# A change to a kernel

A Trainium2 kernel in raw Bass. Each change is traced through the code before it is run; then its result is given, and at the end why.

## The inputs

From the reference program:

~~~python
D_MODEL = 1024
BATCH = 1
SEQ = 512
DEPTH = 2
N_A = DEPTH // 2
N_B = DEPTH - N_A
DIFF_HEADS = 8
DIFF_HEAD_DIM = 64
DIFF_V_DIM = 2 * DIFF_HEAD_DIM
DIFF_QK_WIDTH = DIFF_HEADS * 2 * DIFF_HEAD_DIM
DIFF_V_WIDTH = DIFF_HEADS * DIFF_V_DIM
MLA_HEADS = 8
MLA_NOPE = 128
MLA_ROPE = 64
MLA_V = 128
Q_LORA = 384
KV_LORA = 256
D_FF = 4 * D_MODEL
ROPE_THETA = 10000.0
EPS = 1e-6
SUBLN_EPS = 1e-5
Q_BLOCK = 128
DEPTH_2 = 1
HEAD_DIM = 64
MIX_WIDTH = D_MODEL
GROUP_WIDTH = MIX_WIDTH // 4
CONV_WIDTH = 3
POOL_WINDOWS = (2, 4, 8, 16)
POOL_GROUP = GROUP_WIDTH // len(POOL_WINDOWS)
DSA_HEADS = GROUP_WIDTH // HEAD_DIM
IDX_HEADS = 8
IDX_DIM = 64
DSA_TOPK_MAX = 256
MOBA_HEADS = GROUP_WIDTH // HEAD_DIM
MOBA_BLOCK = 256
MOBA_TOPB_MAX = 3
REL_BUCKETS = 32
REL_MAX_DIST = 128
N_ATTN_HEADS = DSA_HEADS + MOBA_HEADS
D_FF_2 = -(-8 * D_MODEL // (3 * 256)) * 256
PLE_DIM = 256
MOBA_Q_BLOCK = 64
RMS_EPS = 1e-6
IN_COLS = sum(SPLIT_SIZES)
_drawn_inputs = setup_inputs
def setup_inputs(seed=0):
    out = dict(first_inputs(seed))
    for name, value in second_inputs(seed + 1).items():
        if name != "x":
            out[name + "_2"] = value
    return out
def setup_inputs(seed=0):
    import zlib
    import numpy as np
    out = dict(_drawn_inputs(seed))
    spreads = {}
    factors = {'lambda_q2': 8.0,
     'kv_in_norm_g': 7.063,
     'kv_norm_g': 7.062,
     'q_norm_g': 8.0,
     'pool_scale_2': 2.68,
     'g_ple_2': 23.573}
    for name, (base, spread) in spreads.items():
        noise = np.random.default_rng([zlib.crc32(name.encode()), seed]).standard_normal(out[name].shape)
        drawn = base * np.exp(spread * noise) if base else spread * noise
        out[name] = __import__('jax').numpy.asarray(drawn.astype(out[name].dtype))
    for name, factor in factors.items():
        out[name] = (out[name] * factor).astype(out[name].dtype)
    return out
~~~

## The kernel

This version passes the check below. Parts that the changes do not touch are left out, as marked.

~~~python
from contextlib import ExitStack
import numpy as np
import concourse.bass as bass
from concourse import mybir
F32 = mybir.dt.float32
F32R = mybir.dt.float32r
BF16 = mybir.dt.bfloat16
ALU = mybir.AluOpType
ACT = mybir.ActivationFunctionType
AX = mybir.AxisListType
P = 128
S = 512
QT = S // P
D = 1024
KD = D // P
CHUNK = 2048
HEADS = 8
# ... lines 18 to 41 left out
C, T = {}, {}
# ... lines 43 to 45 left out
        C[name], T[name] = c, t
# ... lines 47 to 65 left out
IDX_HEADS, TOPK = 8, 128
# ... lines 67 to 78 left out
FIRST, SECOND = slice(0, KD // 2 * 256), slice(KD // 2 * 256, KD * 256)
HALVES = (slice(0, S // 2), slice(S // 2, S))
RES_DVE, RES_POOL = (0, 3, 5, 7), (1, 2, 4, 6)
AHEAD = {1: (0, 1), 3: (2,), 4: (3,)}
POOL_GROUPS = ((0, slice(0, 64), 0, 2), (0, slice(64, 128), 1, 4), (1, slice(0, 64), 2, 8), (1, slice(64, 128), 3, 16))
# ... lines 84 to 87 left out
    pair, par = jb // 2, jb % 2
# ... lines 89 to 91 left out
T_JOB = [[_t_job(j, i) for i in range(QT)] for j in range(8)]
# ... lines 93 to 99 left out
POOL_LO = (C["w_in2"], C["att2"] + 2)
MIX_PAIR, MIX_POOL, MIX_CONV = (0, 1, 2, 6), (3, 4), (5, 7)
NB_HEAD = (4, 5, 6, 7, 0, 1, 2, 3)
OFF = [P * i * (i + 1) // 2 for i in range(QT)]
# ... lines 104 to 109 stand in the diff
        def sem(name):
            return ctx.enter_context(nc.semaphore(name))
        base = [(nc.sbuf_base + 31) // 32 * 32]
        top = nc.sbuf_usable_end
# ... lines 114 to 122 left out
        raw = [sb(f"raw{s}", [P, CHUNK]) for s in range(2)]
        whi = [sb(f"whi{s}", [P, CHUNK], F32R) for s in range(2)]
        wlo = [sb(f"wlo{s}", [P, CHUNK], F32R) for s in range(2)]
        xa_at = base[0]
        xa_hi, xa_lo = sb("xa_hi", [P, KD, S], F32R), sb("xa_lo", [P, KD, S], F32R)
        xb_at = base[0]
        xb = sb("xb", [P, KD, 2, S], F32R)
        xb_hi, xb_lo = xb[:, :, 0, :], xb[:, :, 1, :]
# ... lines 131 to 150 left out
        gsub = sb("gsub", [P, 1])
# ... lines 152 to 155 left out
        G = base[0]
        K = 1024
        qk_raw = [at(f"qk_raw{j}", [P, 2, 2, S], F32, xb_at + (16 + 8 * j) * K) for j in range(2)]
        v_tok = at("v_tok", [P, QT, D], F32, G)
        stage = [at(f"stage{s}", [P, 2, S], F32, G + (16 + 4 * s) * K) for s in range(2)]
        probs = [at(f"probs{s}", [P, 2, ROWLEN], F32, G + (24 + 10 * s) * K) for s in range(2)]
        pT = [at(f"pT{s}", [P, ROWLEN], F32, G + (44 + 5 * s) * K) for s in range(2)]
        o_raw = [at(f"o_raw{s}", [P, QT, P], F32, G + (54 + 2 * s) * K) for s in range(2)]
# ... lines 164 to 225 left out
        qr_hi = [at(f"qr_hi{j}", [P, S], F32R, xa_at + o * K) for j, o in enumerate((24, 26, 12, 28))]
        qr_lo = at("qr_lo", [P, 4, S], F32R, G + 16 * K)
        ckv = at("ckv", [P, 2, S], F32, G + 36 * K)
        ckv_hi, ckv_lo = (at(n, [P, 2, S], F32R, G + 40 * K + 4 * K * j) for j, n in enumerate(("ckv_hi", "ckv_lo")))
        cq_raw = at("cq_raw", [P, 3, S], F32, G + 48 * K)
        cq_hi, cq_lo = (at(n, [P, 3, S], F32R, G + 54 * K + 6 * K * j) for j, n in enumerate(("cq_hi", "cq_lo")))
        mla_probs = [at(f"mla_probs{s}", [P, ROWLEN], F32, G + 38 * K + 5 * K * s) for s in range(2)]
        mla_pT = [at(f"mla_pT{s}", [P, QT, S], F32, G + 48 * K + 8 * K * s) for s in range(2)]
        u_tmp = at("u_tmp", [P, 2, S], F32, G)
        u_sq = at("u_sq", [P, 2, S], F32, G + 4 * K)
        assert G + 66 * K <= top, (G, top)
# ... lines 237 to 243 stand in the diff
        tile_done = sem("tile_done")
        bank_free = [sem(f"bank_free{b}") for b in range(4)]
        first_full = sem("first_full")
        first_hi = sem("first_hi")
        first_lo = sem("first_lo")
# ... lines 249 to 254 stand in the diff
        gain_loaded = sem("gain_loaded")
        buckets_loaded = sem("buckets_loaded")
        dve_const = sem("dve_const")
# ... lines 258 to 275 left out
        score_free = [sem(f"score_free{c}") for c in range(2)]
# ... lines 277 to 287 left out
        a_done = sem("a_done")
        pn_done = sem("pn_done")
        tr_done = sem("tr_done")
        ptc_done = sem("ptc_done")
# ... lines 292 to 329 left out
        def gains_of(name):
            return lambda k: g(name, k)
# ... lines 332 to 337 left out
        X = dict(qkv=0, diff_o=8, mlp0=16, dkv=24, dq=32, ckv=40, cq=42, mla_o=45, mlp1=53, w_in=61, mix=69, p=77, ffn=79, ple=87)
# ... lines 339 to 347 left out
        def _(sp):
            def load(c, slot):
                if not isinstance(c, int) or c >= 2:
                    sp.wait_ge(wlo_done, c - 1)
                sp.dma_start(raw[slot][:, :], wst[c]).then_inc(raw_full[slot], 16)
# ... lines 353 to 370 left out
            sp.dma_start(raw[0][:, FIRST], wst[0][:, FIRST]).then_inc(first_full, 16)
            load_x(0)
            load_x(1)
            sp.dma_start(raw[0][:, SECOND], wst[0][:, SECOND]).then_inc(raw_full[0], 16)
# ... lines 375 to 378 left out
            for dst, src in consts:
                sp.dma_start(dst, src).then_inc(const_loaded, 16)
# ... lines 381 to 401 left out
            for n in range(HEADS):
# ... lines 403 to 405 left out
                if n >= 2:
                    sp.wait_ge(tile_done, T["mla"] + 4 * (n - 1))
# ... lines 408 to 417 left out
            sp.wait_ge(tile_done, T["wo_b"] + 1)
# ... lines 419 to 423 left out
            sp.wait_ge(tile_done, T["w_in"])
# ... lines 425 to 430 left out
            sp.wait_ge(tile_done, T["w_out"] + 1)
# ... lines 432 to 436 left out
            for j, half in enumerate(HALVES):
# ... lines 438 to 441 left out
        def _(pe):
            def products(out, lhs_hi, lhs_lo, rhs_hi, rhs_lo, first, last):
                pe.matmul(out, lhs_hi, rhs_hi, start=first, stop=False)
                pe.matmul(out, lhs_hi, rhs_lo, start=False, stop=False)
                return pe.matmul(out, lhs_lo, rhs_hi, start=False, stop=last)
            def bank_ready(t, per=0, i=0):
# ... lines 448 to 454 stand in the diff
                    pe.wait_ge(half_lo, half)
                else:
                    pe.wait_ge(wlo_done, c + 1)
                w_hi, w_lo = (w[slot][:, 0:kt * cols].rearrange("p (k m) -> p k m", k=kt) for w in (whi, wlo))
                for a0 in range(0, n, 2):
                    pair = range(a0, min(a0 + 2, n))
                    late = fresh is not None and a0 == 0
                    if pair_hook is not None:
                        pair_hook(a0)
                    for a in pair:
                        bank_ready(t0 + a, per, i)
                    for k in range(kt):
                        if isinstance(c, int) and c == 0 and k == KD // 2:
                            pe.wait_ge(wlo_done, 1)
                        if half is not None and k == KD // 2:
                            pe.wait_ge(wlo_done, c + 1)
                        if hook is not None:
                            hook(k)
# ... lines 473 to 479 stand in the diff
                                continue
                            mm = products(out, w_hi[:, k, m], w_lo[:, k, m], xhi[:, k, :], xlo[:, k, :],
                                          k == 0, k == kt - 1)
                            if k == kt - 1:
                                mm.then_inc(tile_done, 1)
                    for k in range(kt if late else 0):
# ... lines 486 to 492 stand in the diff
                parts = [[w[(c + j) % 2][:, :].rearrange("p (k m) -> p k m", k=KD) for w in (whi, wlo)] for j in range(2)]
                def by_high(j, k, part, start=False):
                    for a in range(2):
                        pe.matmul(ps[(t0 + 2 * j + a) % 4][:, :], parts[j][part][:, k, a * P:(a + 1) * P], xhi[:, k, :],
                                  start=start, stop=False)
                pe.wait_ge(half_lo, 3 * n0 + 1)
                for a in range(2):
                    bank_ready(t0 + a)
                for k in range(KD):
                    if k == KD // 2:
                        pe.wait_ge(wlo_done, c + 1)
# ... lines 504 to 512 left out
                pe.wait_ge(whi_done, c + 2)
# ... lines 514 to 516 left out
                for k in range(KD):
                    if k == KD // 2:
                        pe.wait_ge(wlo_done, c + 2)
                    by_high(1, k, 1)
                for j, (w_hi, _) in enumerate(parts):
                    for k in range(KD):
# ... lines 523 to 528 left out
                        for a in range(2):
                            out, m = ps[(t0 + 2 * j + a) % 4][:, :], slice(a * P, (a + 1) * P)
                            mm = pe.matmul(out, w_hi[:, k, m], xlo[:, k, :], start=False, stop=(k == KD - 1))
                            if k == KD - 1:
                                mm.then_inc(tile_done, 1)
            def tokens(slot, c, t0, xhi, xlo, per=0, i=0, parts=(0, 1)):
                pe.wait_ge(wlo_done, c + 1)
                w_hi = whi[slot][:, :].rearrange("p (k m) -> p k m", k=KD)
                w_lo = wlo[slot][:, :].rearrange("p (k m) -> p k m", k=KD)
                for u in parts:
                    bank_ready(t0 + u, per, i)
                    for half in range(2):
                        q = slice((2 * u + half) * P, (2 * u + half + 1) * P)
                        out = ps[(t0 + u) % 4][:, half * 256:half * 256 + 256]
                        for k in range(KD):
                            mm = products(out, xhi[:, k, q], xlo[:, k, q], w_hi[:, k, :], w_lo[:, k, :],
                                          k == 0, k == KD - 1)
                    mm.then_inc(tile_done, 1)
            def stat(n):
# ... lines 548 to 550 left out
                for q in range(QT):
                    mm = pe.matmul(STAT[:, q:q + 1], ssq[:, q * P:(q + 1) * P], ones[:, :], start=True, stop=True)
                mm.then_inc(stat_done, 1)
            def broadcast(n, src=None):
                if src is None:
                    pe.wait_ge(rstd_t_done, n + 1)
                    src = rstd_t[:, 4 * n:4 * n + 4]
                for q in range(QT):
                    mm = pe.matmul(BC[:, q * P:(q + 1) * P], src[:, q:q + 1].to_broadcast([P, P]), ident[:, :],
                                   start=True, stop=True)
                mm.then_inc(bc_done, 1)
# ... lines 562 to 568 left out
            def linear(stage, pairs, xhi, xlo, fresh, norm=None, hook=None):
                c, t = C[stage], T[stage]
                features(c % 2, c, t, xhi, xlo, fresh=fresh, hook=hook)
                features((c + 1) % 2, c + 1, t + 2, xhi, xlo,
                         hook=(lambda k: late_rstd(norm, k)) if norm is not None else None)
# ... lines 574 to 580 left out
            def mlp(stage, norm, xhi, xlo, hhi, hlo, x0, hid0, rows=False):
                c, t = C[stage], T[stage]
                def one_round(r, first):
                    for u in range(4):
                        hook = None
                        if first and u == 1:
                            hook = lambda k: broadcast(norm) if k == 4 else None
# ... lines 588 to 608 left out
            def diff_scores(n, i):
                banks = score_banks(n)
# ... lines 611 to 618 left out
                else:
                    for comp in range(2):
                        pe.wait_ge(score_free[comp], 4 * n + i)
                q = slice(P * i, P * i + P)
                for comp in range(2):
                    rows = slice(64 * comp, 64 * comp + 64)
                    pe.matmul(ps[banks + comp][:, 0:P * (i + 1)], stage[n % 2][rows, 0, q],
                              stage[n % 2][rows, 1, 0:P * (i + 1)], start=True, stop=True).then_inc(score_done, 1)
            def qkv_part(c, u, halves):
                if u == 0 and 0 in halves:
                    pe.wait_ge(wlo_done, c + 1)
                w_hi, w_lo = (w[c % 2][:, :].rearrange("p (k m) -> p k m", k=KD) for w in (whi, wlo))
                b = CHUNK_BANKS[c] + u
                if 0 in halves:
                    pe.wait_ge(bank_free[b], CHUNK_USE[c])
                    if c == SWAP + 6:
                        pe.wait_ge(score_free[u], 4 * (SWAP + 1))
                for half in halves:
                    if is_rope(c):
                        m = slice(u * P, u * P + P)
                        for k in range(4 * half, 4 * half + 4):
                            mm = products(ps[b][:, :], w_hi[:, k, m], w_lo[:, k, m], xa_hi[:, k, :], xa_lo[:, k, :],
                                          k == 0, k == KD - 1)
                    else:
                        q = slice((2 * u + half) * P, (2 * u + half + 1) * P)
                        for k in range(KD):
                            mm = products(ps[b][:, 256 * half:256 * half + 256], xa_hi[:, k, q], xa_lo[:, k, q],
# ... lines 646 to 652 stand in the diff
                    if j == 0 and not (isinstance(n, int) and n < 1):
                        pe.wait_ge(ptc_done, 4 * n)
# ... lines 655 to 661 stand in the diff
                if not (isinstance(n, int) and n < 1):
                    pe.wait_ge(taken, n)
                for j, i in enumerate(TR_ORDER):
                    pe.wait_ge(ptc_done, 4 * n + j + 1)
                    for kt in range(i + 1):
                        mm = pe.matmul(O_PS[:, i * P:(i + 1) * P], src[:, OFF[i] + kt * P:OFF[i] + (kt + 1) * P],
                                       vals[:, kt, bass.ts(head, P)], start=(kt == 0), stop=(kt == i))
                mm.then_inc(o_done, 1)
            def turn(src, n, x_before):
                pe.wait_ge(on_done, n + 1)
                if not (isinstance(n, int) and n < 1):
                    pe.wait_ge(xl_done, x_before)
                for i in range(QT):
# ... lines 675 to 681 stand in the diff
                    for u in range(2):
                        pe.wait_ge(bank_free[CHUNK_BANKS[c] + u], CHUNK_USE[c] + 1)
                weighted(pT[n % 2], v_tok, n, n, oc_done)
            def diff_step(n):
# ... lines 686 to 689 left out
                diff_transposes(n, (0, 1, 2))
                if n != SWAP:
                    diff_scores(n + 1, 0)
                diff_transposes(n, (3,))
                qkv_part(c, 1, (0,))
                diff_scores(n + 1, 1)
                qkv_part(c, 1, (1,))
                diff_scores(n + 1, 2)
                diff_weighted(n)
# ... lines 699 to 722 stand in the diff
                        pe.wait_ge(xl_done, X["diff_o"] + KD)
# ... lines 724 to 730 stand in the diff
                                pe.matmul(out, w_hi[:, m], xb_hi[:, k, :], start=False, stop=False)
                                pe.matmul(out, w_lo[:, m], xb_hi[:, k, :], start=False, stop=False)
            qkv_part(5, 0, (0,))
            diff_scores(0, 0)
# ... lines 735 to 738 left out
            qkv_part(5, 1, (1,))
            diff_scores(0, 3)
            for n in range(HEADS - 2):
                diff_step(n)
# ... lines 743 to 770 stand in the diff
            stat(2)
            features((c + 1) % 2, c + 1, t + 2, xa_hi, xa_lo, hook=lambda k: broadcast(2) if k == 4 else None)
            features(c % 2, c + 2, t + 4, xb_hi, xb_lo, fresh=(xh_done, xl_done, X["dq"]))
            features((c + 1) % 2, c + 3, t + 6, xb_hi, xb_lo, n=1)
            stat(3)
            c, t = C["ukv"], T["ukv"]
            features(c % 2, c, t, ckv_hi, ckv_lo, kt=2, cols=1024, n=8,
                     fresh=(xh_done, xl_done, X["ckv"]),
                     pair_hook=lambda a: broadcast(3) if a == 2 else None)
            pe.wait_ge(wlo_done, c + 2)
            stat(4)
            w_hi, w_lo = (w[(c + 1) % 2][:, :].rearrange("p (k m) -> p k m", k=2) for w in (whi, wlo))
            for q in range(QT):
                for half in range(2):
                    tt = t + 8 + 2 * q + half
                    bank_ready(tt)
                    for k in range(2):
                        rows, cols = slice(q * P, q * P + P), slice(512 * half, 512 * half + 512)
                        mm = products(ps[tt % 4][:, :], ckv_hi[:, k, rows], ckv_lo[:, k, rows],
                                      w_hi[:, k, cols], w_lo[:, k, cols], k == 0, k == 1)
                    mm.then_inc(tile_done, 1)
# ... lines 792 to 796 left out
            def mla_scores(par, n, tiles):
                if 0 in tiles:
                    pe.wait_ge(mla_full[par], 80 * (n // 2 + 1) if isinstance(n, int) else 80 + 40 * (n - par))
                for i in tiles:
# ... lines 801 to 805 left out
                    pe.matmul(b[:, 0:w], mla_qn[par][:, q], k_nope[:, n, 0:w], start=False, stop=True)\
                        .then_inc(tile_done, 1)
            def mla_weighted(par, n):
# ... lines 809 to 811 left out
                pe.wait_ge(ptc_done, 4 * (HEADS + n) + 4)
                for kt in range(QT):
                    mm = pe.matmul(MLA_O[par][:, P * kt:S], mla_v[par][:, kt, :], mla_pT[par][:, kt, P * kt:S],
                                   start=(kt == 0), stop=(kt == QT - 1))
                mm.then_inc(o_done, 1)
# ... lines 817 to 839 left out
            for q in range(QT):
                for j, sums in enumerate((ssq, sq_tmp)):
                    mm = pe.matmul(STAT[:, 2 * q + j:2 * q + j + 1], sums[:, q * P:(q + 1) * P], ones[:, :],
                                   start=True, stop=True)
            mm.then_inc(stat_done, 1)
# ... lines 845 to 856 left out
            for q in range(QT):
                mm = pe.transpose(STAT[:, IDX_HEADS * q:IDX_HEADS * (q + 1)], ik_iw[64:64 + IDX_HEADS, q * P:(q + 1) * P],
                                  ident[64:64 + IDX_HEADS, 64:64 + IDX_HEADS])
            mm.then_inc(iwt_done, 1)
            def index_scores(i):
                for hd in range(IDX_HEADS):
# ... lines 863 to 869 left out
                    pe.matmul(ps[tt % 4][:, 0:P * (i + 1)], iq[rows, hd // 2, P * i:P * i + P],
                              (ik_iw, ik_odd)[hd % 2][rows, 0:P * (i + 1)], start=True, stop=True).then_inc(tile_done, 1)
            def scores2(pair, tiles):
                jobs = (2 * pair, 2 * pair + 1)
                for i in tiles:
# ... lines 875 to 879 left out
                    for jb in jobs:
# ... lines 881 to 883 left out
                        mm = pe.matmul(ps[T_JOB[jb][i] % 4][:, 0:P * (i + 1)], q[rows, hd // 2, P * i:P * i + P],
# ... lines 885 to 894 left out
            def weighted2(jb):
# ... lines 896 to 901 left out
                for j, i in enumerate(TR_ORDER):
                    pe.wait_ge(ptc_done, 4 * n + j + 1)
                    for kt in range(i + 1):
                        mm = pe.matmul(O_PS[:, i * 64:(i + 1) * 64],
# ... lines 906 to 908 left out
            def turn2(pair):
# ... lines 910 to 912 left out
                for i in range(QT):
                    mm = pe.transpose(OT[:, i * P:(i + 1) * P], o2[pair % 2][:, i, :], ident[:, :])
# ... lines 915 to 928 left out
            for jb in range(8):
                ready = lambda j, i: (bank_free[T_JOB[jb][i] % 4], T_JOB[jb][i] // 4 + 1)
# ... lines 931 to 939 left out
                if jb == 7:
                    pe.wait_ge(pool_d_done, 4)
                    pe.wait_ge(poolw_full, 16)
                    for a in range(2):
                        bank_ready(T_POOL + a)
                        pe.matmul(ps[(T_POOL + a) % 4][:, :], pool_w[:, a, :], pool_d[:, a, :], start=True, stop=True)\
                            .then_inc(tile_done, 1)
# ... lines 947 to 957 left out
            def proj(u):
                c, t = C[f"proj{u}"], T[f"proj{u}"]
                features(c % 2, c, t, p_hi, p_lo, kt=2, cols=512, hook=lambda k: stat(8 + 2 * u) if k == 1 else None)
                features(c % 2, c, t + 2, p_hi, p_lo, kt=2, cols=512, a_from=2,
                         hook=lambda k: broadcast(8 + 2 * u) if k == 0 else None)
# ... lines 963 to 991 left out
            slot = (c + 3) % 2
            features(slot, c + 3, t + 6, xb_hi, xb_lo, n=1)
            w_hi, w_lo = (w[slot][:, :].rearrange("p (k m) -> p k m", k=KD)[:, :, P:2 * P] for w in (whi, wlo))
            for j, half in enumerate(HALVES):
                bank_ready(t + 7 + j)
                for k in range(KD):
                    mm = products(ps[(t + 7 + j) % 4][:, 0:S // 2], w_hi[:, k, :], w_lo[:, k, :],
                                  xb_hi[:, k, half], xb_lo[:, k, half], k == 0, k == KD - 1)
                mm.then_inc(tile_done, 1)
        @block.scalar
        def _(act):
            def hi(c0, j, t_before):
                slot = c0 % 2
                act.wait_ge(raw_full[slot], 16 * (c0 // 2 + 1) + 8 * j)
                if not isinstance(t_before, int) or t_before > 0:
                    act.wait_ge(tile_done, t_before)
                act.activation(whi[slot][:, :], raw[slot][:, :], ACT.Copy).then_inc(whi_done, 1)
            def bank_out(t, per=0, i=0):
                act.wait_ge(bank_free[t % 4], t // 4 + 1 + (per // 4) * i)
            def x_hi(dst, src, scale):
                act.activation(dst, src, ACT.Copy, scale=scale).then_inc(xh_done, 1)
# ... lines 1013 to 1016 left out
            act.activation(whi[0][:, FIRST], raw[0][:, FIRST], ACT.Copy).then_inc(first_hi, 1)
            act.wait_ge(gain_loaded, 16)
            for k in range(KD):
                if k == 4:
                    act.wait_ge(raw_full[0], 16)
                    act.activation(whi[0][:, SECOND], raw[0][:, SECOND], ACT.Copy).then_inc(whi_done, 1)
# ... lines 1023 to 1033 left out
            def take_v(c, u):
                b = CHUNK_BANKS[c] + u
                act.wait_ge(tile_done, 2 * c + u + 1)
# ... lines 1037 to 1048 left out
            def diff_exp(n, i):
                par, banks = n % 2, score_banks(n)
                for comp in range(2):
                    j = 4 * comp + i
                    act.wait_ge(nm_done, 8 * n + 2 * i + comp + 1)
                    if i == 0 and comp == 0 and n >= 2:
                        act.wait_ge(tr_done, 4 * (n - 1))
# ... lines 1056 to 1067 stand in the diff
                if not (isinstance(n, int) and n < 2):
                    act.wait_ge(ot_done, n - 1)
                act.activation(o_raw[par][:, :, :].rearrange("p a b -> p (a b)"), O_PS[:, :],
                               ACT.Copy).then_inc(oc_done, 1)
            def diff_square(par, n):
                act.wait_ge(orstd_done, n)
                act.wait_ge(oc_done, n + 1)
                act.activation(o_sq[:, :], o_raw[par][:, :, :].rearrange("p a b -> p (a b)"), ACT.Square).then_inc(sqo_done, 1)
            def head_hi(dst, n, n0, scale):
                act.wait_ge(ot_done, n0 + n + 1)
                act.activation(dst[:, n, :], OT[:, :], ACT.Copy, scale=scale).then_inc(xh_done, 1)
            def diff_step(n):
                c = head_chunk(n)
                if n >= 2:
                    head_hi(xb_hi, n - 2, 0, gsub[:, 0:1])
                if c is not None:
# ... lines 1084 to 1091 stand in the diff
                    take_v(c, 0)
# ... lines 1093 to 1098 stand in the diff
                    else:
                        take_v(c, 1)
                diff_exp(n + 1, 2)
                if n < 0:
                    take_v(c, 1)
                else:
                    diff_copy_o(n % 2, n)
                diff_exp(n + 1, 3)
# ... lines 1107 to 1122 stand in the diff
                    if u >= ahead:
                        hi(c + u + 1, 0, t + 2 * u)
                    for a in range(2):
                        bank_out(t + 2 * u + a)
                        x_hi(dst[:, 2 * u + a, :], h[:, 2 * u + a, :], gname(2 * u + a))
            def mlp(stage, hhi, dst, gname, rows=False):
                c, t = C[stage], T[stage]
                def one_round(r, first, last):
                    for u in range(4):
# ... lines 1132 to 1135 left out
                        if first and u == 2 and rows:
                            act.wait_ge(rows_mm, 1)
                            act.activation(bias_rows[0:HEADS, :], ps[PT0][0:HEADS, 0:ROWS], ACT.Copy).then_inc(rows_done, 1)
# ... lines 1139 to 1180 left out
            for q in range(QT):
                for half in range(2):
                    tt = t + 8 + 2 * q + half
                    act.wait_ge(tile_done, tt + 1)
# ... lines 1185 to 1202 left out
            def mla_copy_pT(par, n):
                for j, i in enumerate(TR_ORDER):
# ... lines 1205 to 1207 left out
                    act.activation(mla_pT[par][:, 0:i + 1, P * i:P * i + P],
                                   PT[i].rearrange("p (a b) -> p a b", a=i + 1),
                                   ACT.Copy).then_inc(ptc_done, 1)
# ... lines 1211 to 1231 left out
            def index_relu(i):
                for hd in range(IDX_HEADS):
                    j, tt = IDX_HEADS * (i - 1) + hd, T_IDX[i] + hd
                    act.wait_ge(tile_done, tt + 1)
# ... lines 1236 to 1320 left out
            def onto_residual(gname, n0, stage):
                def part(k):
                    done, order = (res_dve, RES_DVE) if k in RES_DVE else (res_pool, RES_POOL)
# ... lines 1324 to 1327 left out
                def second_hi(half):
# ... lines 1329 to 1331 left out
                    part, made = ((FIRST, half_hi), (SECOND, whi_done))[half]
# ... lines 1333 to 1399 left out
        def _(dve):
            def lo(c, slot):
                dve.wait_ge(whi_done, c + 1)
                dve.tensor_tensor(wlo[slot][:, :], raw[slot][:, :], whi[slot][:, :].bitcast(F32),
                                  ALU.subtract).then_inc(wlo_done, 1)
# ... lines 1405 to 1423 left out
            def lo_halves(c, halves=(0, 1)):
                dve.wait_ge(whi_done, c + 1)
                for half in halves:
                    part, made = ((FIRST, half_lo), (SECOND, wlo_done))[half]
# ... lines 1428 to 1450 left out
            for j in range(2):
                dve.tensor_tensor_reduce(out=lam_in[:, 2 * j, :], in0=lam_in[:, 2 * j, :],
                                         in1=lam_in[:, 2 * j + 1, :], scale=1.0, scalar=0.0, op0=ALU.mult,
                                         op1=ALU.add, accum_out=lam_ab[:, j:j + 1]).then_inc(lam_done, 1)
            dve.wait_ge(lam_exp, 1)
            dve.scalar_tensor_tensor(out=neg_lam[:, :], in0=lam_ab[:, 3:4], scalar=-LAMBDA_INIT, in1=lam_ab[:, 2:3],
                                     op0=ALU.add, op1=ALU.subtract).then_inc(dve_const, 1)
            dve.tensor_tensor(g_x2[:, :], gains_all("final"), gains_all("mix_pre"), ALU.mult).then_inc(dve_const, 1)
            dve.tensor_scalar(gsub[:, :], g("subln", 0), 1.0 - LAMBDA_INIT, None, ALU.mult).then_inc(dve_const, 1)
# ... lines 1460 to 1506 left out
            def diff_min(n, i):
                for comp in range(2):
                    j = 4 * comp + i
                    b, w = ps[score_banks(n) + comp], P * (i + 1)
                    dve.wait_ge(score_done, 8 * n + 2 * i + comp + 1)
                    dve.tensor_tensor_reduce(out=b[:, 0:w], in0=b[:, 0:w], in1=mask_row[:, S - w:S], scale=-DIFF_SCALE,
                                             scalar=3e38, op0=ALU.add, op1=ALU.min, accum_out=negmin[:, n % 2, j:j + 1])\
                       .then_inc(nm_done, 1)
            def diff_coefs(n):
                par = n % 2
                s1, s2 = rowsum[:, par, 0:QT], rowsum[:, par, QT:2 * QT]
                for comp in range(2):
                    dve.wait_ge(score_free[comp], 4 * n + 4)
# ... lines 1520 to 1526 left out
            def diff_combine(n):
                par = n % 2
                for i in TR_ORDER:
                    w = slice(OFF[i], OFF[i] + P * (i + 1))
                    dve.scalar_tensor_tensor(out=probs[par][:, 0, w], in0=probs[par][:, 1, w],
                                             scalar=coef2[:, par, i:i + 1], in1=probs[par][:, 0, w],
                                             op0=ALU.mult, op1=ALU.add).then_inc(a_done, 1)
            def diff_mean_square(n):
# ... lines 1535 to 1538 left out
                dve.scalar_tensor_tensor(out=o_ms[:, :], in0=o_ss[:, :], scalar=1.0 / P, in1=eps_o[:, n, :],
                                         op0=ALU.mult, op1=ALU.add).then_inc(oms_done, 1)
            def head_lo(dst, dst_hi, n, x0, scale):
                dve.wait_ge(xh_done, x0 + n + 1)
                dve.scalar_tensor_tensor(out=dst[:, n, :], in0=OT[:, :], scalar=scale,
                                         in1=dst_hi[:, n, :].bitcast(F32),
                                         op0=ALU.mult, op1=ALU.subtract).then_inc(xl_done, 1)
            def diff_step(n):
# ... lines 1547 to 1550 left out
                if c is not None:
                    lo(c + 1, (c + 1) % 2)
                if n >= 2:
                    head_lo(xb_lo, xb_hi, n - 2, X["diff_o"], gsub[:, 0:1])
# ... lines 1555 to 1558 left out
                if n < HEADS - 1:
                    for i in range(3):
                        diff_min(n + 1, i)
                if is_rope(c):
                    rope_part(c, 1)
                if n < HEADS - 1:
                    diff_min(n + 1, 3)
            dve.wait_ge(dve_const, 4)
# ... lines 1567 to 1606 stand in the diff
                    for u in range(4):
                        if not (first and u == 1):
                            lo(c + u + 1 + 8 * r, (c + u + 1) % 2)
                        if first and u == 0:
                            lo(c + 2, c % 2)
# ... lines 1612 to 1621 left out
                    for d in range(4):
                        lo(c + d + 5 + 8 * r, (c + d + 5) % 2)
                        for a in range(2):
                            add_residual(2 * d + a, t + 8 + 2 * d + a, 16, r)
                        if last:
                            for a in range(2):
                                k = 2 * d + a
                                x_lo(dst[:, k, :], h[:, k, :], gname(k), dst_hi[:, k, :], x0 + k)
                one_round(0, True, False)
# ... lines 1631 to 1637 stand in the diff
                tile_ready(tt)
                if scale is None:
                    ins = dve.tensor_tensor(dst, ps[tt % 4][:, :], rstd_f[:, :], ALU.mult)
                else:
                    ins = dve.scalar_tensor_tensor(out=dst, in0=ps[tt % 4][:, :], scalar=scale, in1=rstd_f[:, :],
                                                   op0=ALU.mult, op1=ALU.mult)
                ins.then_inc(bank_free[tt % 4], 1)
            def rope_tables(n_before, scale):
                for j, src in enumerate((cos_t, sin_t)):
                    dve.scalar_tensor_tensor(out=table2[:, j, :], in0=src[:, :], scalar=scale, in1=rstd_f[:, :],
                                             op0=ALU.mult, op1=ALU.mult).then_inc(table_done, 1)
                dve.wait_ge(table_done, n_before + 2)
            lo(c + 1, (c + 1) % 2)
            for k in range(KD):
                x_lo(xb_lo[:, k, :], h[:, k, :], g("attn1", k), xb_hi[:, k, :], X["dq"] + k)
# ... lines 1653 to 1695 left out
            def mla_min(par, n, tiles):
                for i in tiles:
# ... lines 1698 to 1700 left out
                    dve.tensor_tensor_reduce(out=b[:, 0:w], in0=b[:, 0:w], in1=mask_row[:, S - w:S], scale=1.0, scalar=3e38,
                                             op0=ALU.add, op1=ALU.min, accum_out=negmin[:, par, i:i + 1]).then_inc(nm_done, 1)
# ... lines 1703 to 1736 left out
            dve.tensor_scalar(ms_t[:, 24:28], pairs[:, :, 0], 1.0 / D, EPS, ALU.mult, ALU.add).then_inc(ms_done, 1)
# ... lines 1738 to 1743 left out
            dve.tensor_scalar(ms_t[:, 28:32], r1_ms[:, :], EPS, None, ALU.add).then_inc(ms_done, 1)
# ... lines 1745 to 1764 left out
            def index_sum(i):
                row = idx_score[:, IDX_OFF[i]:IDX_OFF[i] + P * (i + 1)]
                for hd in range(IDX_HEADS):
                    j, tt = IDX_HEADS * (i - 1) + hd, T_IDX[i] + hd
                    src = idx_relu[:, j % 2, 0:P * (i + 1)]
# ... lines 1770 to 1831 left out
            def pool_mean(j):
                a, rows, src, w = POOL_GROUPS[j]
# ... lines 1834 to 1910 left out
            def onto_residual(n, gname, gnext, x0, n0, c_next):
# ... lines 1912 to 1919 left out
                def add(k):
# ... lines 1921 to 1969 left out
            def down(r):
                c, t = C[f"dn{r}"], T[f"dn{r}"]
                for u in range(4):
                    lo(c + u + 1, (c + u + 1) % 2)
                    for a in range(2):
# ... lines 1975 to 1978 left out
                        if r == 1:
                            b0 = T["dn0"] + k
# ... lines 1981 to 2030 left out
        def _(pool):
# ... lines 2032 to 2099 left out
            norm_tiles(T["wo_a"], 1)
            with pool.Fori(0, ROUNDS) as r:
                hidden(T["mlp0"], xb_hi, xb_lo, 0, r)
            norm_tiles(T["mlp0"] + 56, 2)
# ... lines 2104 to 2142 left out
            for a, windows in ((0, ((0, 1, 1), (1, 2, 3))), (1, ((2, 1, 1), (3, 2, 3), (2, 4, 7), (3, 8, 15)))):
                tt = T_PROJ[4 + a]
                pool.wait_ge(bank_free[tt % 4], tt // 4 + 1)
                src = pool_v[:, a, :]
                for dst, shift, low in windows:
# ... lines 2148 to 2150 left out
                    src = pool_s[dst]
# ... lines 2152 to 2204 left out
        for part in range(2):
# ... lines 2206 to 2217 left out
    for part in range(2):
# ... lines 2219 to 2221 left out
    for part in range(2):
# ... lines 2223 to 2233 left out
    for tiles, first in ((MIX_CONV, 0), (MIX_POOL, 2), (MIX_PAIR[2:], 4), (MIX_PAIR[:2], 6)):
# ... lines 2235 to 2300 left out
~~~

## The check

Each version is built for the chip and then run in the instruction-level simulator with its race detector on. The run must end, and the outputs must be finite and agree with the reference within bounds. A version can fail by a data race, a semaphore race, a deadlock, NaN or inf, wrong values, a read of memory that it has not written, or a refusal by the build. The simulator fills memory that was never written with NaN and refuses most reads of bytes that still belong to an earlier tile.

## Change 1, to the kernel above

~~~diff
--- before.py
+++ after.py
@@ -104,6 +104,7 @@
 ROWLEN = P * QT * (QT + 1) // 2
 TR_ORDER = (1, 0, 2, 3)
 TR_BANK = (1, 3, 3, 4)
+WO_BANKS = (0, 1, 4, 5, 2, 3, 4, 5)
 def build(nc, wst, xT, gains, cos, sin, ident_in, mask_in, lam, pT_in, tab_in, buckets_in, pool_w_in, pool_fix_in, outT):
     ctx = ExitStack()
     with ctx:
@@ -237,7 +238,8 @@
         ps = [ctx.enter_context(nc.psum_tensor(f"ps{b}", [P, S], F32)) for b in range(8)]
         STAT, BC, PT0, O_PS, OT = ps[6], ps[7], 4, ps[6], ps[7]
         MLA_O = (ps[6], ps[7])
-        PT = [ps[PT0 + b][:, col:col + P * (i + 1)] for i, (b, col) in enumerate(((0, 0), (1, 0), (0, P), (1, 0)))]
+        PT, PT_LAST = ([ps[b0 + b][:, col:col + P * (i + 1)] for i, (b, col) in enumerate(((0, 0), (1, 0), (0, P), (1, 0)))]
+                       for b0 in (PT0, 2))
         raw_full = [sem(f"raw_full{s}") for s in range(2)]
         whi_done = sem("whi_done")
         wlo_done = sem("wlo_done")
@@ -249,6 +251,7 @@
         half_lo = sem("half_lo")
         half_hi = sem("half_hi")
         half_ssq = sem("half_ssq")
+        wo_half = sem("wo_half")
         zeros_done = sem("zeros_done")
         x_loaded = [sem(f"x_loaded{i}") for i in range(4)]
         const_loaded = sem("const_loaded")
@@ -448,7 +451,7 @@
                 if not isinstance(i, int) or t // 4 + (per // 4) * i > 0:
                     pe.wait_ge(bank_free[t % 4], t // 4 + (per // 4) * i)
             def features(slot, c, t0, xhi, xlo, kt=KD, cols=256, n=2, a_from=0, per=0, i=0, fresh=None,
-                         hook=None, pair_hook=None, half=None):
+                         hook=None, pair_hook=None, half=None, banks=(0, 1, 2, 3)):
                 if isinstance(c, int) and c == 0:
                     pe.wait_ge(first_lo, 1)
                 elif half is not None:
@@ -473,7 +476,7 @@
                         if late:
                             pe.wait_ge(fresh[0], fresh[2] + k + 1)
                         for a in pair:
-                            out, m = ps[(t0 + a) % 4][:, :], slice((a_from + a) * P, (a_from + a + 1) * P)
+                            out, m = ps[banks[(t0 + a) % 4]][:, :], slice((a_from + a) * P, (a_from + a + 1) * P)
                             if late:
                                 pe.matmul(out, w_hi[:, k, m], xhi[:, k, :], start=(k == 0), stop=False)
                                 pe.matmul(out, w_lo[:, k, m], xhi[:, k, :], start=False, stop=False)
@@ -486,7 +489,7 @@
                         pe.wait_ge(fresh[1], fresh[2] + k + 1)
                         for a in pair:
                             m = slice((a_from + a) * P, (a_from + a + 1) * P)
-                            mm = pe.matmul(ps[(t0 + a) % 4][:, :], w_hi[:, k, m], xlo[:, k, :], start=False, stop=(k == kt - 1))
+                            mm = pe.matmul(ps[banks[(t0 + a) % 4]][:, :], w_hi[:, k, m], xlo[:, k, :], start=False, stop=(k == kt - 1))
                             if k == kt - 1:
                                 mm.then_inc(tile_done, 1)
             def features_two(c, t0, xhi, xlo, fresh, norm, n0):
@@ -646,7 +649,7 @@
                                           w_hi[:, k, :], w_lo[:, k, :], k == 0, k == KD - 1)
                 if 1 in halves:
                     mm.then_inc(tile_done, 1)
-            def transposes(src, ready, n, part=range(QT)):
+            def transposes(src, ready, n, part=range(QT), into=PT):
                 for j in part:
                     i = TR_ORDER[j]
                     pe.wait_ge(*ready(j, i))
@@ -655,7 +658,7 @@
                     elif j == 3:
                         pe.wait_ge(ptc_done, 4 * n + 1)
                     for kt in range(i + 1):
-                        mm = pe.transpose(PT[i][:, kt * P:(kt + 1) * P],
+                        mm = pe.transpose(into[i][:, kt * P:(kt + 1) * P],
                                           src[:, OFF[i] + kt * P:OFF[i] + (kt + 1) * P], ident[:, :])
                     mm.then_inc(tr_done, 1)
             def weighted(src, vals, head, n, taken):
@@ -675,7 +678,8 @@
                     mm = pe.transpose(OT[:, i * P:(i + 1) * P], src[:, i, :], ident[:, :])
                 mm.then_inc(ot_done, 1)
             def diff_transposes(n, part=range(QT)):
-                transposes(probs[n % 2][:, 0, :], lambda j, i: (a_done, 4 * n + j + 1), n, part)
+                transposes(probs[n % 2][:, 0, :], lambda j, i: (a_done, 4 * n + j + 1), n, part,
+                           PT_LAST if n == HEADS - 1 else PT)
             def diff_weighted(n):
                 if n % 2 == 0:
                     c = 3 * (n // 2) + 2
@@ -699,24 +703,29 @@
                 diff_scores(n + 1, 3)
                 if n >= 1:
                     turn(o_raw[(n - 1) % 2], n - 1, X["diff_o"] + n - 1)
-            def out_part(u, ks):
-                c, t = C["wo_a"] + u, T["wo_a"] + 2 * u
-                w_hi, w_lo = (w[c % 2][:, :].rearrange("p (k m) -> p k m", k=KD) for w in (whi, wlo))
-                if ks[0] == 0:
+            def out_part(u, ks, tiles=(0, 1)):
+                c, t, slot = C["wo_a"] + u, T["wo_a"] + 2 * u, (0, 1, 2)[u]
+                w_hi, w_lo = (w[slot][:, :].rearrange("p (k m) -> p k m", k=KD) for w in (whi, wlo))
+                if ks[0] == 0 and 0 in tiles:
+                    if u == 1:
+                        pe.wait_ge(wo_half, 1)
                     pe.wait_ge(wlo_done, c + 1)
-                    for a in range(2):
-                        bank_ready(t + a)
-                        if u == 1:
-                            pe.wait_ge(score_free[a], 4 * HEADS)
+                    if u == 0:
+                        for a in range(2):
+                            bank_ready(t + a)
+                    else:
+                        pe.wait_ge(ptc_done, 4 * (HEADS - 2 + u))
                 for k in ks:
                     pe.wait_ge(xl_done, X["diff_o"] + k + 1)
-                for a in range(2):
+                for a in tiles:
                     for k in ks:
                         m = slice(a * P, a * P + P)
-                        mm = products(ps[(t + a) % 4][:, :], w_hi[:, k, m], w_lo[:, k, m], xb_hi[:, k, :], xb_lo[:, k, :],
-                                      k == 0, False)
+                        mm = products(ps[WO_BANKS[2 * u + a]][:, :], w_hi[:, k, m], w_lo[:, k, m], xb_hi[:, k, :],
+                                      xb_lo[:, k, :], k == 0, u == 2 and k == KD - 1)
+                    if u == 2 and ks[-1] == KD - 1:
+                        mm.then_inc(tile_done, 1)
             def out_last():
-                k, t = KD - 1, T["wo_a"]
+                k = KD - 1
                 pe.wait_ge(xh_done, X["diff_o"] + KD)
                 for part in (0, 1):
                     if part:
@@ -724,7 +733,7 @@
                     for u in range(2):
                         w_hi, w_lo = (w[(C["wo_a"] + u) % 2][:, :].rearrange("p (k m) -> p k m", k=KD)[:, k, :] for w in (whi, wlo))
                         for a in range(2):
-                            out, m = ps[(t + 2 * u + a) % 4][:, :], slice(a * P, a * P + P)
+                            out, m = ps[WO_BANKS[2 * u + a]][:, :], slice(a * P, a * P + P)
                             if part:
                                 pe.matmul(out, w_hi[:, m], xb_lo[:, k, :], start=False, stop=True).then_inc(tile_done, 1)
                             else:
@@ -743,28 +752,32 @@
             n = HEADS - 2
             out_part(0, (0, 1, 2))
             diff_scores(n + 1, 0)
-            diff_transposes(n)
+            diff_transposes(n, (0, 1, 2))
+            out_part(0, (3,), (0,))
+            diff_transposes(n, (3,))
+            out_part(0, (3,), (1,))
             diff_scores(n + 1, 1)
-            out_part(0, (3,))
+            turn(o_raw[(n - 1) % 2], n - 1, X["diff_o"] + n - 1)
+            out_part(0, (4,))
             diff_scores(n + 1, 2)
             diff_weighted(n)
             diff_scores(n + 1, 3)
-            out_part(0, (4,))
-            turn(o_raw[(n - 1) % 2], n - 1, X["diff_o"] + n - 1)
+            out_part(0, (5,))
             n = HEADS - 1
             out_part(1, (0, 1, 2))
             diff_transposes(n)
-            out_part(1, (3, 4))
+            out_part(1, (3,))
+            diff_weighted(n)
+            out_part(1, (4, 5))
             turn(o_raw[(n - 1) % 2], n - 1, X["diff_o"] + n - 1)
-            diff_weighted(n)
-            for ks in ((5,), (6,)):
-                for u in range(2):
-                    out_part(u, ks)
+            out_part(2, (0, 1))
             turn(o_raw[n % 2], n, X["diff_o"] + n)
+            out_part(0, (6,))
+            out_part(1, (6,))
             out_last()
+            out_part(2, tuple(range(2, KD)))
             c, t = C["wo_a"], T["wo_a"]
-            features(2, c + 2, t + 4, xb_hi, xb_lo)
-            features((c + 3) % 2, c + 3, t + 6, xb_hi, xb_lo)
+            features((c + 3) % 2, c + 3, t + 6, xb_hi, xb_lo, banks=WO_BANKS[0:2] + WO_BANKS[6:8])
             mlp("mlp0", 1, xa_hi, xa_lo, xb_hi, xb_lo, X["mlp0"], 0)
             c, t = C["dkv"], T["dkv"]
             features(c % 2, c, t, xa_hi, xa_lo, fresh=(xh_done, xl_done, X["dkv"]))
@@ -1056,12 +1069,13 @@
                     act.activation(probs[par][:, comp, OFF[i]:OFF[i] + P * (i + 1)], ps[banks + comp][:, 0:P * (i + 1)],
                                    ACT.Exp, bias=negmin[:, par, j:j + 1], scale=-1.0,
                                    accum_out=rowsum[:, par, j:j + 1]).then_inc(score_free[comp], 1)
-            def copy_pT(pT, par, n):
-                for j, i in enumerate(TR_ORDER):
+            def copy_pT(pT, par, n, part=range(QT), src=PT):
+                for j in part:
+                    i = TR_ORDER[j]
                     act.wait_ge(tr_done, 4 * n + TR_BANK[j])
                     if j == 0 and not (isinstance(n, int) and n < 2):
                         act.wait_ge(o_done, n - 1)
-                    act.activation(pT[par][:, OFF[i]:OFF[i] + P * (i + 1)], PT[i],
+                    act.activation(pT[par][:, OFF[i]:OFF[i] + P * (i + 1)], src[i],
                                    ACT.Copy).then_inc(ptc_done, 1)
             def diff_copy_o(par, n):
                 act.wait_ge(o_done, n + 1)
@@ -1084,8 +1098,11 @@
                     hi(c + 1, 0, 2 * c)
                 elif n == HEADS - 2:
                     hi(C["wo_a"] + 1, 0, T["wo_a"])
+                if n == HEADS - 2:
+                    copy_pT(pT, n % 2, n, (0, 1, 2))
                     diff_exp(n + 1, 0)
-                if n >= 0:
+                    copy_pT(pT, n % 2, n, (3,))
+                elif n >= 0:
                     copy_pT(pT, n % 2, n)
                 values = c is not None and not is_rope(c)
                 if values and n >= 0:
@@ -1093,6 +1110,8 @@
                 if n < HEADS - 2:
                     diff_exp(n + 1, 0)
                 diff_exp(n + 1, 1)
+                if n == HEADS - 2:
+                    head_hi(xb_hi, n - 1, 0, gsub[:, 0:1])
                 if values:
                     if n < 0:
                         take_v(c, 0)
@@ -1107,16 +1126,15 @@
             act.wait_ge(dve_const, 4)
             for n in range(-1, HEADS - 1):
                 diff_step(n)
-            head_hi(xb_hi, HEADS - 3, 0, gsub[:, 0:1])
             diff_square(0, HEADS - 2)
             c = C["wo_a"] + 2
             act.wait_ge(raw_full[c % 2], 16 * (c // 2 + 1))
             act.activation(whi[2][:, :], raw[c % 2][:, :], ACT.Copy).then_inc(whi_done, 1)
-            copy_pT(pT, 1, HEADS - 1)
-            head_hi(xb_hi, HEADS - 2, 0, gsub[:, 0:1])
+            copy_pT(pT, 1, HEADS - 1, src=PT_LAST)
             diff_copy_o(1, HEADS - 1)
             diff_square(1, HEADS - 1)
-            head_hi(xb_hi, HEADS - 1, 0, gsub[:, 0:1])
+            for n in (HEADS - 2, HEADS - 1):
+                head_hi(xb_hi, n, 0, gsub[:, 0:1])
             def residual(stage, dst, gname, ahead=0):
                 c, t = C[stage], T[stage]
                 for u in range(4):
@@ -1567,40 +1585,46 @@
             dve.wait_ge(mask_row_done, 2)
             for n in range(-1, HEADS - 2):
                 diff_step(n)
+            def lo_half(part, done):
+                dve.tensor_tensor(wlo[1][:, part], raw[1][:, part], whi[1][:, part].bitcast(F32),
+                                  ALU.subtract).then_inc(done, 1)
             n = HEADS - 2
             diff_mean_square(n - 1)
             diff_coefs(n)
             diff_combine(n)
-            for i in range(2):
-                diff_min(n + 1, i)
+            diff_min(n + 1, 0)
             head_lo(xb_lo, xb_hi, n - 2, X["diff_o"], gsub[:, 0:1])
+            dve.wait_ge(whi_done, C["wo_a"] + 2)
+            lo_half(FIRST, wo_half)
+            diff_min(n + 1, 1)
             diff_min(n + 1, 2)
-            lo(C["wo_a"] + 1, 1)
+            head_lo(xb_lo, xb_hi, n - 1, X["diff_o"], gsub[:, 0:1])
+            lo_half(SECOND, wlo_done)
             diff_min(n + 1, 3)
             n = HEADS - 1
             diff_coefs(n)
             diff_combine(n)
             diff_mean_square(n - 1)
-            head_lo(xb_lo, xb_hi, n - 2, X["diff_o"], gsub[:, 0:1])
             dve.wait_ge(tr_done, 4 * n)
             dve.wait_ge(whi_done, C["wo_a"] + 3)
             dve.tensor_tensor(wlo[2][:, :], raw[0][:, :], whi[2][:, :].bitcast(F32), ALU.subtract).then_inc(wlo_done, 1)
-            head_lo(xb_lo, xb_hi, n - 1, X["diff_o"], gsub[:, 0:1])
             diff_mean_square(n)
-            head_lo(xb_lo, xb_hi, n, X["diff_o"], gsub[:, 0:1])
-            def residual(stage, dst, dst_hi, gname, x0, ahead=0):
+            for n in (HEADS - 2, HEADS - 1):
+                head_lo(xb_lo, xb_hi, n, X["diff_o"], gsub[:, 0:1])
+            def residual(stage, dst, dst_hi, gname, x0, ahead=0, banks=(0, 1, 2, 3) * 2):
                 c, t = C[stage], T[stage]
                 for u in range(4):
                     if u >= ahead:
                         lo(c + u + 1, (c + u + 1) % 2)
                     for a in range(2):
-                        add_residual(2 * u + a, t + 2 * u + a)
+                        add_residual(2 * u + a, t + 2 * u + a, bank=banks[2 * u + a])
                     for a in range(2):
                         k = 2 * u + a
                         x_lo(dst[:, k, :], h[:, k, :], gname(k), dst_hi[:, k, :], x0 + k)
-            def add_residual(k, t, per=0, i=0):
+            def add_residual(k, t, per=0, i=0, bank=None):
                 tile_ready(t, per, i)
-                dve.tensor_tensor(h[:, k, :], ps[t % 4][:, :], h[:, k, :], ALU.add).then_inc(bank_free[t % 4], 1)
+                dve.tensor_tensor(h[:, k, :], ps[t % 4 if bank is None else bank][:, :], h[:, k, :],
+                                  ALU.add).then_inc(bank_free[t % 4], 1)
             def mlp(stage, norm, dst, dst_hi, gname, x0, hid0):
                 c, t = C[stage], T[stage]
                 def one_round(r, first, last):
@@ -1631,7 +1655,7 @@
                 with dve.Fori(1, ROUNDS - 1) as r:
                     one_round(r, False, False)
                 one_round(ROUNDS - 1, False, True)
-            residual("wo_a", xa_lo, xa_hi, gains_of("mlp0"), X["mlp0"], ahead=2)
+            residual("wo_a", xa_lo, xa_hi, gains_of("mlp0"), X["mlp0"], ahead=2, banks=WO_BANKS)
             mlp("mlp0", 1, xa_lo, xa_hi, gains_of("kv_in"), X["dkv"], 0)
             c, t = C["dkv"], T["dkv"]
             def take_scaled(dst, tt, scale=None):
~~~

### Trace

1. Hunks in order.
 - `WO_BANKS = (0, 1, 4, 5, 2, 3, 4, 5)` maps the eight wo_a tiles to PSUM banks.
 - `PT_LAST` repeats the four PT views in banks 2 and 3.
 - New semaphore `wo_half`.
 - `features` gains `banks`; `transposes` gains `into`; head 7 transposes into `PT_LAST`.
 - `out_part` gains u = 2 (slot 2, banks 2, 3) and a tile subset; u = 1 moves to banks 4, 5. `out_last` follows the map.
 - The PE order for heads 6 and 7 is rearranged.
 - ACT: `copy_pT` gains `part` and `src`; `head_hi` for head 5 moves between the exps of head 7; `head_hi` 6 moves to the end, just before that of 7.
 - DVE: wlo[1] is made in halves; `head_lo` moves; `residual` gains `banks=(0, 1, 2, 3) * 2`, and `add_residual` gains `bank`. Only the wo_a call passes `WO_BANKS`.

2. Tile base of wo_a. The qkv stage counts `2 * c + u` over 3072/256 = 12 chunks, so T["wo_a"] = 24, 24 % 4 = 0. Old u = 1 used banks 2, 3 and waited on `score_free[a], 4 * HEADS`, so head 7's scores sit in banks 2, 3.

3. Does head 7's transpose overwrite scores still being read? `transposes` waits for `a_done` 29. DVE makes that after `diff_coefs(7)`, which waits `score_free[comp], 4 * n + 4` = 32, so all head 7 exps are done. In bank 3 the i = 1 view is overwritten by i = 3 only after `ptc_done, 4 * n + 1`. Closed.

4. out_part(1) in banks 4, 5 waits `ptc_done` 4 * 7 = 28: all head 6 copies are out of PT. out_part(2) in banks 2, 3 waits 32: all head 7 copies are out. Each starts its bank with `k == 0`. Neither shares an open group with a transpose. Closed.

5. K coverage. u = 0: 0-2, 3 (tile 0, then tile 1), 4, 5, 6, then 7 in `out_last`. u = 1: 0-2, 3, 4-5, 6, 7. u = 2: 0-1, 2-7. `tile_done` rises four times in `out_last`, twice in out_part(2), then twice in `features`: the order of T is kept.

6. Head 6 as a possible cycle. PE: transposes 0-2 (tr_done 27), then j = 3 waits ptc_done 25. ACT copies 0, 1, 2 before `diff_exp(7, 0)`, so 25 comes. scores(7, 1) needs score_free 29, from exp(7, 0), after `diff_min(7, 0)`. turn(5) needs xl_done X+5, from `head_lo` of head 4, ahead of diff_min(7, 1). ACT's `head_hi` 5 needs ot_done 6, and turn(5) precedes scores(7, 2). out_part(0, (5,)) needs `head_lo` 5, after diff_min(7, 2). No cycle.

7. Head 7. diff_weighted(7) needs oc_done 7 and ptc_done 32; turn(6) needs on_done 7, fed by `diff_square(0, 6)` and `diff_mean_square(6)`. ACT then runs copy_o(7) (o_done 8, ot_done 6), square(7), head_hi(6) (ot_done 7), head_hi(7) (ot_done 8). DVE runs mean_square(7), head_lo(6), head_lo(7); turn(7) needs xl X+7, from head_lo(6). OT is rewritten only after that. No cycle, and no OT overlap.

8. wlo[1] halves. FIRST increments `wo_half`, SECOND increments `wlo_done`; out_part(1) waits both. whi[1] was made after tile_done T["wo_a"], and DVE waits `whi_done` C+2, so earlier readers are finished. wlo[2] still waits `tr_done` 28 and whi_done C+3. Closed.

9. Early `head_hi` of head 5 writes xb k = 5, bytes 20-24 K, inside qk_raw0 (16-24 K). Head 7 scores have already run by exp(7, 1), so its stage exists. The stage loads are left out; nothing printed breaks this.

10. wo_a banks afterwards. Tile 30 goes to `banks[(30) % 4]` = 4 and waits `bank_free[2]` for tile 26, which DVE read from WO_BANKS[2] = 4. mlp0 tile 34 in bank 2 follows PE's wait for tile 32 on bank_free[0], which covers tile 28 from bank 2. Closed.

11. The default `banks=(0, 1, 2, 3) * 2` is right only for a stage with T % 4 = 0, because PE's default in `features` is `banks[(t0 + a) % 4]`. Which other stage uses `residual`? `ahead=0` and `gains_of` point to wo_b, the other output projection before an mlp. That call is in left-out lines, and the diff changes no such call.

12. T["wo_b"] by count. wo_a 24 + 8 = 32. mlp0: T + 56 is the last round's down part with 16 tiles a round, so 64 tiles, giving dkv = 96. dkv: `features(c % 2, c, t...)` 2, the next 2, `t + 4` 2, `t + 6 ... n=1` 1, so 7 tiles. Since tile_done counts real tiles, no padding can hide there, and ukv = 103. ukv: n=8 plus 4 * 2 = 16, giving 119. The q up-projection is left out, but 8 nope tiles plus 4 rope tiles (or 8 with swapped copies) is a multiple of 4. mla: 8 heads of 4 (`T["mla"] + 4 * (n - 1)`) = 32. So T["wo_b"] % 4 = 3 unless the unseen stage has an odd count.

13. Result with remainder 3. PE puts the first wo_b tile t in bank 3 and t+1 in bank 0. Old DVE read `ps[t % 4]` = ps[3]. New DVE waits tile_done t+1 and reads `banks[0]` = ps[0]. PE, in a pair, issues tile t+1's last matmul to bank 0 after tile t's increment, so that write is unordered with the DVE read. The Trainium skill's PSUM page calls a TensorE write with a VectorE read in one bank and quadrant a collision. The sums would also be those of the wrong tile, but the unordered access is met first.

14. Weighing. The wo_a rearrangement closes everywhere on printed lines. The weak place is the residual default, which replaced `t % 4` by a fixed table starting at 0, while seven dkv tiles shift later stages by 3. The wo_b call and q tile count are not printed, so the fault is likely rather than certain. The forecast is a data race on bank 0 in the wo_b residual.

Verdict before the run: it fails with a data race (chance of passing: 38 in 100).

### Result

The version failed with a data race.

~~~text
PsumBankConflict: PSUM bank conflict (core 0): DVE READ(ps0) and the earlier PE WRITE(ps0) both use PSUM bank 0, partitions 0-31, and nothing orders them: the earlier instruction is PE instruction #3438 and engine DVE is only synchronized with PE instructions through #3437.
Prior Instruction I-3777 :  PE Matmult out=[dt.float32@ps0_set:[[512, 128], [1, 512]]] in=[dt.float32r@xa_lo_57_set+3584:[[4096, 128], [1, 512]], dt.float32r@whi1_53_set+1920:[[2048, 128], [1, 128]]] start_tensor_calc=False stop_tensor_calc=True tile_size=(128, 128) tile_position=(0, 0)  update:S[tile_done]++1
Current Instruction I-10520 : DVE TensorTensor wait:S[tile_done]>=164 out=[dt.float32@h_49_set:[[4096, 128], [1, 512]]] in=[dt.float32@ps0_set:[[512, 128], [1, 512]], dt.float32@h_49_set:[[4096, 128], [1, 512]]] op=AluOpType.add  update:S[bank_free3]++1
~~~

## Trying a fix

Steps 11 to 13 found it: `S[tile_done]>=164` and `bank_free3` mean tile 163, remainder 3, yet `banks[0]` reads ps0, where PE #3438 is unordered. The stage is likely wo_b. A repair can restore `t % 4` for every `residual` without a map; the default does that.

~~~diff
--- before.py
+++ after.py
@@ -1612,5 +1612,5 @@
             for n in (HEADS - 2, HEADS - 1):
                 head_lo(xb_lo, xb_hi, n, X["diff_o"], gsub[:, 0:1])
-            def residual(stage, dst, dst_hi, gname, x0, ahead=0, banks=(0, 1, 2, 3) * 2):
+            def residual(stage, dst, dst_hi, gname, x0, ahead=0, banks=(None,) * 8):
                 c, t = C[stage], T[stage]
                 for u in range(4):
~~~

With `None`, `add_residual` falls back to `ps[t % 4]`, so tile 163 is read from ps3, the bank PE fills and `bank_free3` frees. The wo_a call still passes `WO_BANKS`. No count or space changes. The remaining risk is a second fault hidden behind the stop, such as wrong values from the rearranged wo_a sums, whose products and banks agree on printed lines. A pass is expected. Chance of passing: 93 in 100.

The patched version passed the check.

The pass confirms that tile 163 is again read from the bank its wait covers, and shows no further simulator fault; the patched version was not run on a chip. The patch cures the fault and gives up nothing: `WO_BANKS` and the wo_a rearrangement stay, and no wait is added. The name wo_b remains a guess at left-out lines. `add_residual` already had a safe default, and no other printed place needs mending.

## Why change 1 failed

The rule: a consumer has to read the bank that the producer filled for the tile that its wait covers; another mapping will do if both sides agree on it and the producer's waits cover the earlier use of the mapped bank, as they do for wo_a. PE's default in `features` takes the bank as `banks[(t0 + a) % 4]`; the table `(0, 1, 2, 3) * 2`, indexed from the stage's first tile, agrees with it only when the stage starts at a multiple of 4. Before the change, `ps[t % 4]` kept the read in step with the wait.

A chip would be harmed too. The read takes the bank of tile 164 in place of that of tile 163, so the sum is wrong whatever the timing. If the read meets the write, the Trainium skill's PSUM page makes a TensorE write and a VectorE read in one bank and quadrant at the same time a `PSUM_COLLISION`.

The trace in hindsight. The forecast was right. Step 13 decided it, on the default map questioned in step 11.

Step 9 is false: "Head 7 scores have already run by exp(7, 1)". Only `diff_scores(7, 0)` and `diff_scores(7, 1)` must have run. The moved `head_hi` needs ot_done 6 from turn(5), which PE issues before `diff_scores(n + 1, 2)`, so two of the four may still be pending. Its byte range is too wide as well: `head_hi` writes only the high half of k = 5, bytes 20-22 K, and `head_lo` writes 22-24 K.

Step 11 guessed that wo_b uses `residual`, and step 12 rested on unprinted q tiles. The result agrees with both: 119 + 12 + 32 = 163, remainder 3, though the call itself is not printed. Step 12's proviso "unless the unseen stage has an odd count" is too narrow: any count that is not a multiple of 4 changes the remainder, so 10 tiles would give 1. The patched version's pass shows no simulator fault in the wo_a reordering of steps 3 to 10.

To carry over. When a bank index computed from the running tile number is replaced by a table with a default, compute the start tile modulo the number of banks in turn (4 here) for every stage that keeps the default, and compare the consumer's bank with the producer's.
